# A change to a kernel

A Trainium2 kernel in raw Bass. Each change is traced through the code before it is run; then its result is given, and at the end why.

## The inputs

From the reference program:

~~~python
D_MODEL = 1024
BATCH = 1
SEQ = 256
DEPTH = 2
GRID_W = 64
CTX_LEN = 256
EPS = 1e-6
A_WIDTH = 512
A_CONV = 3
B_HEADS = 4
B_DK = 128
B_DV = 128
B_CONV = 3
B_CHUNK = 64
B_QK = B_HEADS * B_DK
B_VW = B_HEADS * B_DV
IN_EVEN = 3 * A_WIDTH + 2 * B_QK + 2 * B_VW + 4 * B_HEADS
MIX_EVEN = A_WIDTH + B_VW
C_HEADS = 8
C_Q_LORA = 384
C_KV_LORA = 256
C_NOPE = 128
C_ROPE = 64
C_VDIM = 128
C_QBLOCK = 128
IN_ODD = C_Q_LORA + C_KV_LORA + C_ROPE
MIX_ODD = C_HEADS * C_VDIM
ROPE_BASE = 10000.0
P_HEADS = 8
P_NKEYS = 128
P_NEXP = P_NKEYS * P_NKEYS
P_DKEY = 128
P_TOPK = 16
P_BLOCK = 128
N_EVEN = (DEPTH + 1) // 2
N_ODD = DEPTH // 2
kernel_name = 'hybrid_conv_deltanet_mla_peer_dit'
~~~

The reference program's inputs, by name, type and shape:

~~~text
x: float32 [1, 256, 1024]
c: float32 [1, 1024]
ctx: float32 [1, 256, 1024]
c_ctx: float32 [1024]
w_mod: float32 [2, 1024, 6144]
b_mod: float32 [2, 6144]
norm1: float32 [2, 1024]
norm2: float32 [2, 1024]
ev_w_in: float32 [1, 1024, 3600]
ev_a_conv: float32 [1, 3, 512]
ev_qkv_conv: float32 [1, 3, 1536]
ev_a_log: float32 [1, 2, 4]
ev_dt_bias: float32 [1, 2, 4]
ev_o_norm: float32 [1, 128]
ev_w_out: float32 [1, 1024, 1024]
od_w_in: float32 [1, 1024, 704]
od_q_norm: float32 [1, 384]
od_kv_norm: float32 [1, 256]
od_w_uq: float32 [1, 384, 1536]
od_w_ukv: float32 [1, 256, 2048]
od_w_out: float32 [1, 1024, 1024]
p_w_q: float32 [2, 1024, 1024]
p_keys: float32 [2, 8, 2, 128, 64]
p_u: float32 [2, 16384, 1024]
p_v: float32 [2, 16384, 1024]
norm_f: float32 [1024]
~~~

## The kernel

This version passes the check below. Parts that the changes do not touch are left out, as marked.

~~~python
from contextlib import ExitStack
import numpy as np
import concourse.bass as bass
from concourse import mybir
F32 = mybir.dt.float32
U32 = mybir.dt.uint32
ALU = mybir.AluOpType
ACT = mybir.ActivationFunctionType
AX = mybir.AxisListType.X
P = 128
D = 1024
KT = D // P
# ... lines 13 to 20 left out
PH = 8
# ... lines 22 to 39 left out
        self.sem = sem
# ... lines 41 to 46 left out
    def mark(self, ins, event):
        assert self.events[self.done] == event, (self.events[self.done], event)
        self.done += 1
        ins.then_inc(self.sem, 1)
class Steps:
    def __init__(self, eng, sem):
        self.eng, self.sem, self.n = eng, sem, 0
# ... lines 54 to 70 left out
def blank(n):
    for _ in range(n):
        yield
SECOND_CHUNK = 8
def both_chunks(chunk, s):
    def later(q):
        yield from blank(SECOND_CHUNK)
        yield from chunk(q)
# ... lines 79 to 89 left out
def beside(main, rest, part=lambda n: None):
    n = N_COLUMNS
    for i, _ in enumerate(y for y in main if y is not PART):
        for _ in range(2):
# ... lines 94 to 100 left out
def qkv_groups(s, g):
    if s:
        yield from blank(2)
# ... lines 104 to 116 left out
def rest_groups(s, g):
# ... lines 118 to 123 left out
        g.append(("bg", s, j))
        yield
    for t in (2 * s, 2 * s + 1):
# ... lines 127 to 132 stand in the diff
        yield
        for n in ("D", "KK", "QK"):
            g.extend((n, q, d) for d in range(2))
# ... lines 136 to 148 left out
    yield from both_chunks(chunk, s)
    if s == 0:
        g += [("ybT", 0), ("out0", 0, 0), ("out0", 0, 1), ("ybT", 1), ("out0", 1, 0)]
        g += [("ht", "p0", 0, h) for h in range(2)] + [("out0", 1, 1), ("q0a",)]
        g += [("ht", "p0", 1, h) for h in range(2)] + [("s0", 0, 0), ("q0b",), ("q0", 0, 2)]
# ... lines 154 to 160 stand in the diff
        g += [("s0", t, 3) for t in tiles]
    yield from blank(N_COLUMNS)
EARLY_TILES = (0, 1, 2)
# ... lines 164 to 167 left out
FIXED_BANK |= {("sc", HC + i): bank for i, bank in enumerate((0, 1, 2, 3, 1, 2, 2, 3))}
FIXED_BANK |= {("pT", HC + i): bank for i, bank in enumerate((0, 1, 0, 3, 3, 1, 2, 3))}
FIXED_BANK |= {("oT", p): bank for p, bank in enumerate((0, 0, 0, 1))}
FIXED_BANK |= {("s1", 2, 1, p): bank for p, bank in enumerate((1, 2))}
# ... lines 172 to 197 left out
def late_groups(g):
# ... lines 199 to 201 left out
    g += units("sc", 2) + units("pT", 1) + [("s1", 2, 1, p) for p in range(2)] + [("oT", 1)]
    g += units("pT", 2) + units("sc", 3) + [("oT", 2)] + units("pT", 3) + [("oT", 3)]
    g += [("out1", 3, 0), ("out1", 3, 1)] + pair(2, 2) + pair(2, 3)
# ... lines 205 to 210 stand in the diff
    first = [("ht", "m0", t, h) for t in (0, 1) for h in range(2)]
    for stages in (qkv_groups(0, first),):
        whole(stages)
    beside(mixer_groups(0, first), rest_groups(0, first))
    for names in WOVEN:
# ... lines 216 to 221 stand in the diff
    late_groups(second)
    return first + second
MODS = [(0, c) for c in (0, 2, 1, 3, *range(4, 12))] + [(1, c) for c in range(12)]
N_COLUMNS = 4
ROWS = 8
# ... lines 227 to 229 left out
    for _ in stages:
# ... lines 231 to 241 left out
def weight_loads():
    mods = [(("mod", i, c), ("mod", i, c)) for i, c in MODS]
    w_in = w_in_loads()
    loads = mods[:2] + w_in[:1] + mods[2:N_COLUMNS] + w_in[1:]
    places = list(FIRST_PLACES)
    loads += mods[N_COLUMNS:]
    loads += [(("w_out0", 0, c), ("out0", 1, c)) for c in range(2)]
# ... lines 249 to 251 left out
    loads += [(("w_out0", 1, c), ("out0", 3, c), c) for c in range(2)]
    loads += [(("w_q0", 1, c), ("q0", 1, 4 * c + 3), c) for c in range(2)]
    return loads
def build(nc, T, out):
    with ExitStack() as ctx:
        def sb(name, shape, dt=F32):
            return ctx.enter_context(nc.sbuf_tensor(name, shape, dt))
        def sem(name):
            return ctx.enter_context(nc.semaphore(name))
# ... lines 261 to 264 left out
        small = sb("small", [P, 1024])
# ... lines 266 to 289 left out
        mods = nc.dram_tensor("mods", (2, 2, 6, D), F32, kind="Internal").ap()
# ... lines 291 to 311 left out
        def mixer_memory(s):
# ... lines 313 to 332 left out
            if s == 0:
                m |= {"yb": area(15360, 4, 256), "kdK": area(12288, 2, 512), "R": [area(16384, 2, 512), area(5120, 2, 512)],
                      "tmp": [area(18432, 2, 512), area(6144, 2, 512)], "gate": area(19456, D),
                      "rows": area(8192, 2, 512), "modbc": area(0, 2, D), "hT": area(22528, KT, 256),
                      "qT": area(20480, PH, 256), "keys": area(12288, PH, 256), "osq": area(0, 2, 512)}
            else:
                w = lambda at, *shape: area(at, *shape, of=wring)
                m |= {"yb": area(20480, 4, 256), "kdK": w(10752, 2, 512), "R": [w(8192, 2, 512), w(5120, 2, 512)],
                      "tmp": [w(9216, 2, 512), w(6144, 2, 512)], "gate": w(8192, D),
                      "rows": w(9216, 2, 512), "modbc": w(10240, 2, D), "hT": w(8192, KT, 256),
# ... lines 343 to 351 left out
        peer_gate = area(10240, 2, D, of=wring)
# ... lines 353 to 391 left out
        peer_gate1 = area(5120, D, of=wring)
        gain_f = area(4096, D, of=wring)
        final = [area(21504, D), area(22528, D)]
        sT = small[:, 0:16]
        ab = small[:, 16:80].rearrange("p (t c) -> p t c", t=NTOK)
        ssq = small[:, 80:104]
        rstd = small[:, 104:128]
        alog = small[:, 128:136]
        dtb = small[:, 136:144]
        nexpa = small[:, 144:152]
        gdec = small[:, 152:184].rearrange("p (t c) -> p t c", t=NTOK)
        g1 = small[:, 184:216].rearrange("p (t c) -> p t c", t=NTOK)
        g2 = small[:, 216:248].rearrange("p (t c) -> p t c", t=NTOK)
# ... lines 405 to 410 stand in the diff
        def decay_to(d, t):
            at = 8 * d + 4 * (t % 2)
# ... lines 413 to 419 left out
        ossq = small[:, 376:392]
        orst = small[:, 392:408]
        lssq = small[:, 408:416]
        lrst = small[:, 416:424]
        smax = small[:, 424:440]
        nsmax = small[:, 440:456]
        ssum = small[:, 456:472]
        srec = small[:, 472:488]
        new_max, all_max, all_nmax, max_diff, alpha, new_sum, all_sum, all_rec, alpha_rec = (
            small[:, 840 + HC * i:840 + HC * i + HC] for i in range(9))
        sTin = small[:, 488:504]
        eps_col = small[:, 504:505]
        ogain = small[:, 512:640]
        GROUPS = group_names()
        N_FIRST = GROUPS.index(WOVEN[0][0])
        product = Order(sem("product_done"), GROUPS)
# ... lines 436 to 441 stand in the diff
        consts_landed = sem("consts_landed")
        ident_landed = sem("identity_landed")
# ... lines 444 to 449 left out
        bc_names = [("g0", 0), ("g0", 1), ("p0", 0), ("p0", 1), ("keys0", 0), ("keys0", 1),
                    ("m1",), ("lat",), ("g1",), ("p1",), ("keys1",), ("pg0",), ("pg1",), ("nf",)]
        bc_landed = {n: sem("landed_" + "_".join(map(str, n))) for n in bc_names}
        act_steps = sem("act_steps")
        dve_steps = sem("dve_steps")
        norm_events = ([(n, t) for s in range(2) for n in ("m0", "p0") for t in (2 * s, 2 * s + 1)]
# ... lines 456 to 492 left out
        x_ready = Order(sem("x_ready"), [("m0", t) for t in range(NTOK)] + [("p0", t) for t in range(NTOK)]
# ... lines 494 to 540 left out
        def out_bank(pe, name):
            bank, before = place_of[name]
            if before:
                pe.wait_ge(bank_free[bank], before)
            return ps[:, bank, :]
        def in_bank(eng, name):
            eng.wait_ge(product.sem, product.count(name))
            return ps[:, bank_of(name), :]
        def free_bank(ins, name):
            ins.then_inc(bank_free[bank_of(name)], 1)
        def taken(eng, name):
            bank, before = place_of[name]
            eng.wait_ge(bank_free[bank], before + 1)
# ... lines 554 to 569 left out
        def load_weight(sp, name, src):
# ... lines 571 to 575 left out
            sp.dma_start(weight_slot(slot), src).then_inc(w_landed[slot], 16)
# ... lines 577 to 579 left out
        def load_half(sp, i):
# ... lines 581 to 583 left out
            else:
                sp.wait_ge(product.sem, product.count((("out0", 1, 1), ("q0", 0, 3))[i // 2]))
            src = T["ev_w_in"][c][:, 2048 * half:2048 * half + 2048]
            sp.dma_start(half_slot(i), src).then_inc(half_landed[i % 4], 16)
# ... lines 588 to 631 left out
        def norm_act(act, stage, t, dst, first):
            e = ssq_ready.count((stage, t)) - 1
            act.wait_ge(*first)
# ... lines 635 to 637 left out
        def norm_dve(dve, step, stage, t, dst, gain, shift):
# ... lines 639 to 643 left out
            if shift is not None:
                step(last)
                last = nc.vector.tensor_tensor(dst, dst, shift, ALU.add)
            h_ready.mark(last, (stage, t))
        def norm_pe(pe, stage, t, src):
            pe.wait_ge(h_ready.sem, h_ready.count((stage, t)))
            for half in range(2):
                name = ("ht", stage, t, half)
                bank = out_bank(pe, name)
                for j in range(4):
                    c = 4 * half + j
                    last = nc.tensor.transpose(bank[:, j * P:(j + 1) * P], src[:, c * P:(c + 1) * P], const(IDENT))
                product.mark(last, name)
        def norm_take(eng, copy, stage, t, half, slot, dst=None):
            bank = in_bank(eng, ("ht", stage, t, half))
            free_bank(copy((hT if dst is None else dst)[:, 4 * half:4 * half + 4, tok(slot)], bank.rearrange("p (k t) -> p k t", k=4)),
                      ("ht", stage, t, half))
        def norm_scale_dve(dve, t, dst, stage="m0"):
# ... lines 662 to 664 left out
            h_ready.mark(nc.vector.tensor_scalar(dst, x[:, t, :], rstd[:, e:e + 1], None, ALU.mult), (stage, t))
# ... lines 666 to 697 left out
        def residual_half(dve, product_name, stage, t, c, gate, rows):
            cols = slice(512 * c, 512 * c + 512)
            bank = in_bank(dve, (product_name, t, c))
            free_bank(nc.vector.tensor_tensor(rows[:, c, :], bank, gate[:, cols], ALU.mult), (product_name, t, c))
# ... lines 702 to 706 left out
        def wait_stored(eng, n):
            for m in (n - 1, n):
                eng.wait_ge(rows_stored[m % 2], 32 * (m // 2 + 1))
        def mixer_dma(sp, s):
            m = MEM[s]
            last = 2 * s + 1
            if s == 1:
# ... lines 714 to 727 stand in the diff
                sp.wait_ge(h_ready.sem, h_ready.count(("p0", last)))
            else:
# ... lines 730 to 735 stand in the diff
            tiles = (2 * s, 2 * s + 1)
            def take_score(t, j):
                free_bank(copy(m["score"][:, t - 2 * s, 2 * j:2 * j + 2, :],
                               in_bank(act, ("s0", t, j)).rearrange("p (h n) -> p h n", h=2)), ("s0", t, j))
            def chunk(q):
# ... lines 741 to 750 left out
                yield from blank(3)
# ... lines 752 to 769 left out
                yield from blank(4)
# ... lines 771 to 776 left out
                yield from blank(2)
            yield from both_chunks(chunk, s)
            act.wait_ge(s_ready.sem, s_ready.count((2 * s + 1, 1)))
            act.wait_ge(product.sem, product.count(("dS", 2 * s + 1, 1)))
            for i, t in enumerate(tiles):
# ... lines 782 to 787 left out
            def take_yb(t):
                free_bank(copy(m["yb"][:, :, tok(t - tiles[0])], heads(in_bank(act, ("ybT", t)))), ("ybT", t))
            if s == 0:
                yield
                norm = lambda t: norm_act(act, "p0", t, m["hx2"][:, t, :], (x_ready.sem, x_ready.count(("m0", t))))
# ... lines 793 to 796 left out
                norm_take(act, copy, "p0", 0, 0, 0, m["hT"])
                norm(1)
                free_bank(copy(m["qT"][:, 0:2, tok(0)], two_heads(("q0a",))), ("q0a",))
                for half in range(2):
                    norm_take(act, copy, "p0", 1, half, 1, m["hT"])
# ... lines 802 to 806 left out
                        take_score(h % 2, (h - 2) // 2)
                yield
                return
# ... lines 810 to 817 stand in the diff
            yield
            for i, t in enumerate(tiles):
                norm_take(act, copy, "p0", t, 0, i, m["hT"])
                yield
            for _ in range(WEIGHT_STAGES):
                yield
            for h in range(PH):
                free_bank(copy(m["qT"][:, h, :], in_bank(act, ("q0", s, h))[:, 0:256]), ("q0", s, h))
                if h >= 2 and h % 2 == 0:
                    take_score(tiles[0], h // 2 - 1)
                yield
            take_score(tiles[0], 3)
            yield
        def mixer_dve(dve, s):
            V, step = nc.vector, dve_step
            m = MEM[s]
            tiles = (2 * s, 2 * s + 1)
# ... lines 835 to 845 left out
            def chunk(q):
# ... lines 847 to 867 left out
                for d in range(2):
                    taken(dve, ("KK", q, d))
                    b4 = beta[:, unit(q, d), 4 * d:4 * d + 4].unsqueeze(2).broadcast_to((P, HB, HALF))
# ... lines 871 to 972 left out
            yield from both_chunks(chunk, s)
            yield
            for i, t in enumerate(tiles):
# ... lines 976 to 987 left out
            if s == 0:
                dve.wait_ge(bc_landed["g0", s], 16)
                dve.wait_ge(bc_landed["p0", s], 16)
                def residual(t, c):
                    residual_half(dve, "out0", "m0", t, c, m["gate"], m["rows"])
                def norm(t):
                    norm_dve(dve, step, "p0", t, m["hx2"][:, t, :], m["modbc"][:, 1, :], m["modbc"][:, 0, :])
# ... lines 995 to 998 left out
                norm_take(dve, V.tensor_copy, "p0", 0, 1, 0, m["hT"])
# ... lines 1000 to 1003 left out
                first_ranks_dve(RANKS[0:2])
                yield
# ... lines 1006 to 1018 stand in the diff
            yield
            yield
            for i, t in enumerate(tiles):
                norm_take(dve, V.tensor_copy, "p0", t, 1, i, m["hT"])
                yield
            for _ in range(WEIGHT_STAGES):
                yield
            for h in range(PH):
                if h >= 2 and h % 2:
                    take_score(tiles[1], h // 2 - 1)
                yield
            take_score(tiles[1], 3)
            yield
        def accumulate(dst, pairs, first=True, last=True):
# ... lines 1033 to 1038 stand in the diff
            tiles = (2 * s, 2 * s + 1)
            def by_head(name, lhsT, rhs, op=M):
                bank = out_bank(pe, name)
                for h in range(HB):
                    dst = bank[:, h * P:(h + 1) * P]
                    last = (M(dst, lhsT(h), rhs(h), start=True, stop=True) if op is M else TR(dst, lhsT(h), rhs(h)))
# ... lines 1045 to 1047 left out
            def by_block(name, lhsT, rhs, plus=None):
                bank = over_blocks(out_bank(pe, name))
                for u in range(2 * HB):
                    for i in range(2):
                        dst, c = bank[rows_of(i), u, :], rows_of(i)
                        last = M(dst, lhsT[c, u, :], rhs[c, u, :], start=True, stop=plus is None)
                        if plus is not None:
                            last = M(dst, block_ident_(i), plus[c, u, :], start=False, stop=True)
# ... lines 1056 to 1064 left out
            def scores(t, j):
                pe.wait_ge(bc_landed["keys0", s], 16)
# ... lines 1067 to 1074 left out
            def first_scores():
                w = [weights(pe, ("w_out0", s, c)).rearrange("p (k n) -> p k n", k=KT) for c in range(2)]
                pe.wait_ge(ya_ready, 2)
                def from_a(t, c):
                    accumulate(out_bank(pe, ("out0", t, c)), [(m["ya"][:, k, tok(t)], w[c][:, k, :]) for k in range(4)],
                               True, False)
                def from_b(t, c):
                    taken(pe, ("ybT", t))
                    product.mark(accumulate(ps[:, bank_of(("out0", t, c)), :],
                                            [(m["yb"][:, k, tok(t)], w[c][:, 4 + k, :]) for k in range(4)], False, True),
                                 ("out0", t, c))
                def turn_b(t):
                    pe.wait_ge(yb_ready.sem, yb_ready.count(t))
                    by_head(("ybT", t), lambda h: m["oacc"][:, t, h * P:(h + 1) * P], ident, TR)
                def first_queries(t, name):
                    wq = weights(pe, ("w_q0", s, 0)).rearrange("p (k n) -> p k n", k=KT)
                    for half in range(2):
                        taken(pe, ("ht", "p0", t, half))
# ... lines 1093 to 1106 left out
                norm_pe(pe, "p0", 0, m["hx2"][:, 0, :])
# ... lines 1108 to 1202 left out
            yield from both_chunks(chunk, s)
# ... lines 1204 to 1207 left out
                yield
                return
            for i, t in enumerate(tiles):
# ... lines 1211 to 1217 stand in the diff
                taken(pe, ("ybT", t))
                for c in range(2):
                    w = weights(pe, ("w_out0", s, c)).rearrange("p (k n) -> p k n", k=KT)
                    bank = out_bank(pe, ("out0", t, c))
# ... lines 1222 to 1226 left out
                    product.mark(last, ("out0", t, c))
# ... lines 1228 to 1230 left out
            for i, t in enumerate(tiles):
                norm_pe(pe, "p0", t, m["hx2"][:, i, :])
                yield
            for _ in range(WEIGHT_STAGES):
                yield
            for t in tiles:
                for half in range(2):
                    taken(pe, ("ht", "p0", t, half))
            for h in range(PH):
# ... lines 1240 to 1245 left out
                if h >= 2:
                    scores(tiles[h % 2], h // 2 - 1)
                yield
            for t in tiles:
# ... lines 1250 to 1258 left out
        def woven_heads_pe(pe):
            m = MEM[0]
            for names in WOVEN:
                for name in names:
                    if name[0] == "q0":
                        first_query_of_head(pe, name[2])
                        continue
                    t, j = name[1:]
                    bank = out_bank(pe, name)
                    for k in range(2):
                        h = 2 * j + k
                        taken(pe, ("q0", 0, h))
                        last = nc.tensor.matmul(bank[:, 256 * k:256 * k + 256], m["qT"][:, h, tok(t)], m["keys"][:, h, :],
                                                start=True, stop=True)
                    product.mark(last, name)
                yield
        def woven_heads_act(act):
            copy, m = nc.scalar.copy, MEM[0]
            for names in WOVEN:
                for name in names:
                    if name[0] == "q0":
                        free_bank(copy(m["qT"][:, name[2], :], in_bank(act, name)[:, 0:256]), name)
                        continue
                    t, j = name[1:]
                    free_bank(copy(m["score"][:, t, 2 * j:2 * j + 2, :],
                                   in_bank(act, name).rearrange("p (h n) -> p h n", h=2)), name)
                yield
# ... lines 1286 to 1318 left out
        def qkv_pe(pe, s):
            M = nc.tensor.matmul
            h = MEM[s]["hT0"]
            tiles = (2 * s, 2 * s + 1)
# ... lines 1323 to 1376 left out
        def qkv_act(act, s):
# ... lines 1378 to 1382 left out
            if s:
                act.wait_ge(product.sem, product.count(("q0", 0, 7)))
                for i, t in enumerate((2, 3)):
# ... lines 1386 to 1435 left out
        def qkv_dve(dve, s):
# ... lines 1437 to 1443 left out
            if s:
                yield
                for i, t in enumerate((2, 3)):
# ... lines 1447 to 1449 left out
                for t in (2, 3):
                    modulated_dve(dve, s, t)
# ... lines 1452 to 1457 stand in the diff
                                        op0=ALU.mult, op1=ALU.min))
            dve.sem_inc(sp_dve, 1)
# ... lines 1460 to 1484 left out
            step(V.scalar_tensor_tensor(out=gdec[:, at, :], in0=g1[:, at, :], scalar=-1.0,
                                        in1=nexpa.unsqueeze(1).broadcast_to(across), op0=ALU.mult, op1=ALU.mult))
# ... lines 1487 to 1495 left out
        def rest_pe(pe, s):
            h = MEM[s]["hT0"]
            for b in range(4):
                bank = out_bank(pe, ("ga", s, b))
                for i in range(2):
                    w = w_in_block(pe, s, 1 + i, b)
                    last = accumulate(bank[:, 256 * i:256 * i + 256], [(w[:, k, :], h[:, k, :]) for k in range(KT)])
                    if i == 0:
                        yield
                product.mark(last, ("ga", s, b))
                yield
            for j in range(2):
                bank = out_bank(pe, ("bg", s, j))
                for i in range(2):
                    w = w_in_block(pe, s, 0, 2 * j + i)
                    last = accumulate(bank[:, 256 * i:256 * i + 256], [(w[:, k, :], h[:, k, :]) for k in range(KT)])
                    if i == 0:
                        yield
                product.mark(last, ("bg", s, j))
                yield
            for i in range(2):
                t = 2 * s + i
                bank = out_bank(pe, ("z", t))
                for half in range(2):
                    if s == 0:
                        w = weights(pe, ("w_in", 6))[:, 2048 * half:2048 * half + 2048]
                    else:
                        w = half_weights(pe, 6, half)
                    w = w.rearrange("p (k n) -> p k n", k=4)
                    last = accumulate(bank, [(h[:, 4 * half + k, tok(i)], w[:, k, :]) for k in range(4)],
                                      half == 0, half == 1)
                    if half == 0:
                        yield
                product.mark(last, ("z", t))
                yield
        def rest_act(act, s):
            A_, copy = nc.scalar.activation, nc.scalar.copy
            m = MEM[s]
            def scaled(b):
                taken(act, ("ga", s, b))
                xa_conv.mark(A_(m["ya"][:, b, :], m["u"][:, b % 2, :], ACT.Copy, scale=conv_w[:, b, 1:2]), (s, b))
            for b in range(4):
                yield
                if b >= 2:
                    taken(act, ("ga", s, b - 2))
                gate_taken.mark(copy(m["cg"][:, b % 2, :], in_bank(act, ("ga", s, b))[:, 0:256]), (s, b))
                if b >= 1:
                    scaled(b - 1)
                yield
            yield
            scaled(3)
            yield
            yield from blank(2)
            for t in (2 * s, 2 * s + 1):
                yield
                free_bank(A_(m["z"][:, t % 2, :], in_bank(act, ("z", t)), ACT.Silu), ("z", t))
                yield
# ... lines 1553 to 1616 left out
        def mod_dve(dve, n):
# ... lines 1618 to 1620 left out
            row = mod_row[n % ROWS]
            V.tensor_tensor(row, ps[:, 6 + n % 2, 0:P], row, ALU.add).then_inc(mod_taken, 1)
# ... lines 1623 to 1644 left out
        def first_block(block):
            @block.sync
            def _(sp):
# ... lines 1648 to 1657 left out
                sp.dma_start(small[:, 672:800], T["w_ab"]).then_inc(w_ab_landed, 16)
# ... lines 1659 to 1676 left out
            def _(pool):
# ... lines 1678 to 1686 left out
                pool.dma_start(alog, T["a_log"].partition_broadcast(P)).then_inc(consts_landed, 16)
                pool.dma_start(dtb, T["dt_bias"].partition_broadcast(P)).then_inc(consts_landed, 16)
                pool.dma_start(ogain, T["o_norm"].partition_broadcast(P)).then_inc(consts_landed, 16)
# ... lines 1690 to 1735 left out
            def _(pe):
# ... lines 1737 to 1747 left out
                first = first_half_pe(pe)
# ... lines 1749 to 1796 left out
        for n, (gk, slot) in enumerate(RING_SLOT.items()):
# ... lines 1798 to 1832 left out
        def head_act(act, G, par, rank_next, between=lambda: None):
            act.wait_ge(ranked, G + 1)
            for j in range(len(groups_of(G))):
                if j in STAGE_AT:
                    between()
# ... lines 1838 to 1856 left out
            else:
                nc.vector.tensor_tensor(by_banks(place), by_banks(place), straight_sum(T_), ALU.add).then_inc(peer_straight, 1)
            dve.wait_ge(peer_straight, T_ + 1)
# ... lines 1860 to 1866 stand in the diff
            else:
                dve.wait_ge(product.sem, product.count(("q1", 3, 3)))
            for i in range(2):
# ... lines 1870 to 1898 left out
        def head_pe(pe, G, between=lambda: None):
            for j, ks in enumerate(groups_of(G)):
                if j in STAGE_AT:
                    between()
# ... lines 1903 to 1920 left out
        def rank_dve(G, par):
# ... lines 1922 to 1933 left out
            step(*[V.max_index(top_idx[:, p, 8:16], top_val[:, p, 8:16], left) for p, _, left in both],
                 V.tensor_tensor(square, top_val[:, 0, :].unsqueeze(2).broadcast_to((P, TOPK, TOPK)),
# ... lines 1936 to 1951 left out
            step(V.tensor_tensor(onehot[:, :, :, :], iota16[:, :].unsqueeze(1).unsqueeze(1).broadcast_to(across),
                                 pos_ab[:, :, :].unsqueeze(3).broadcast_to(across), ALU.is_equal))
            yield
            step(V.tensor_tensor(onehot[:, :, :, :], onehot[:, :, :, :],
                                 top_idx[:, :, :].unsqueeze(2).broadcast_to(across), ALU.mult))
# ... lines 1957 to 1974 left out
        def rank_steps(rank, first, last):
            for _ in range(first, last):
                next(rank)
        def head_dve(dve, G, place, rank_next, rank_after, between=lambda starts: None, sum_before=lambda: None):
            for k in range(TOPK):
# ... lines 1980 to 1987 left out
                if k % GRP == GRP - 1:
                    between(k // GRP in STAGE_AT)
                else:
                    between(False)
# ... lines 1992 to 1999 left out
        def heads_dve(dve, heads, between=lambda starts: None, at_head=lambda G: None):
            first, last = heads[0] // PH, heads[-1] // PH
            ranks = {G: RANKS[G] for G in heads}
            for G in heads:
                T_ = G // PH
                at_head(G)
                head_dve(dve, G, tile_place(T_), ranks.get(G + 1), ranks.get(G + 2), between,
                         (lambda: tile_sum_dve(dve, T_ - 1, tile_place(T_ - 1))) if T_ > first and G % PH == 0
# ... lines 2008 to 2012 left out
            return hx2[:, T_, :] if T_ < NTOK else hx2_1[T_ - 2]
        def first_ranks_dve(ranks):
# ... lines 2015 to 2026 stand in the diff
        def weave(stages):
            return lambda: next(stages, None)
        def behind(*parts):
            yield
            for stages in parts:
                yield from stages
        def in_turn(*parts):
            for stages in parts:
                yield from stages
        def by_part(stages):
# ... lines 2037 to 2039 left out
            def between(starts):
# ... lines 2041 to 2046 left out
            return between
        EARLY_AT = (2 * PH + 1, 3 * PH + 1)
        def weave_at(G):
            return sum(G >= first for first in EARLY_AT)
        def load_late(sp, name, dst, src):
            sp.dma_start(dst, src).then_inc(late_landed[name], 16)
# ... lines 2053 to 2093 left out
        def rope(dve, dst, src, t, nh, tmp, last_read=None):
# ... lines 2095 to 2161 left out
        def early_pe(pe, tiles):
            sums_copied(pe, max(tiles))
            for t in tiles:
                if t == 0:
                    pe.wait_ge(bc_landed["m1",], 32)
# ... lines 2167 to 2186 left out
        def early_act(act, tiles):
            copy = nc.scalar.copy
            for t in tiles:
                if t == 0:
                    free_bank(copy(small[:, 800:832], in_bank(act, ("mcol",))[:, 0:32]), ("mcol",))
                norm_act(act, "m1", t, xn[t], (x_ready.sem, x_ready.count(("p0", max(t, 1)))))
# ... lines 2193 to 2211 left out
        def early_dve(dve, tiles):
            dve.wait_ge(bc_landed["lat",], 48)
# ... lines 2214 to 2315 left out
        def part_act(act):
            copy = nc.scalar.copy
            yield from blank(BLANK_QUERIES + 1)
# ... lines 2319 to 2339 left out
        def part_dve(dve, head_now):
            V = nc.vector
            yield from blank(BLANK_QUERIES)
            rope_queries(dve, 2)
            yield from blank(4)
# ... lines 2345 to 2359 left out
        def sums_and_mixer(block):
            table = T["experts0"]
            @block.sync
            def _(sp):
# ... lines 2364 to 2370 left out
                sp.dma_start(lat_gain[:, 0:QL], T["q_norm"].partition_broadcast(P)).then_inc(bc_landed["lat",], 16)
                sp.dma_start(lat_gain[:, QL:QL + KVL], T["kv_norm"].partition_broadcast(P)).then_inc(bc_landed["lat",], 16)
                sp.dma_start(rope_cs, T["rope"]).then_inc(bc_landed["lat",], 16)
                wait_stored(sp, len(MODS) - 1)
                for s in range(2):
                    sp.dma_start(mod_rows1[16 * s:16 * s + 16], mods[1, s, 0:2].rearrange("v (k p) -> (v k) p", p=P)).then_inc(
                        bc_landed["m1",], 16)
# ... lines 2378 to 2382 left out
            @block.gpsimd
            def _(pool):
# ... lines 2385 to 2391 stand in the diff
                    if G % PH == PH - 1:
# ... lines 2393 to 2399 stand in the diff
            @block.vector
            def _(dve):
                head = [0]
                weaves = [by_part(behind(woven_heads_dve(dve), qkv_dve(dve, 1), rest_dve(dve, 1), mixer_dve(dve, 1))),
                          by_part(behind(early_dve(dve, (0, 1)))), by_part(behind(early_dve(dve, (2,)), part_dve(dve, lambda: head[0])))]
# ... lines 2405 to 2414 left out
        def unit_scores_pe(pe, p):
# ... lines 2416 to 2418 left out
            for i, u in enumerate(pair_of(p)):
# ... lines 2420 to 2445 left out
        def unit_outputs_pe(pe, p):
            bank = out_bank(pe, ("oT", p))
            for i, u in enumerate(pair_of(p)):
# ... lines 2449 to 2456 left out
        def second_block(block):
            @block.sync
            def _(sp):
# ... lines 2460 to 2467 left out
                sp.dma_start(keys1, T["keys1"]).then_inc(bc_landed["keys1",], 16)
# ... lines 2469 to 2474 left out
            def _(pool):
                pool.wait_ge(x_ready.sem, x_ready.count(("p0", 3)))
                pool.dma_start(shift_p1, mods[1, 1, 3].partition_broadcast(P)).then_inc(bc_landed["p1",], 16)
                pool.dma_start(scale_p1, mods[1, 1, 4].partition_broadcast(P)).then_inc(bc_landed["p1",], 16)
                pool.wait_ge(product.sem, product.count(("qrT", 2)))
                pool.dma_start(gate1, mods[1, 1, 2].partition_broadcast(P)).then_inc(bc_landed["g1",], 16)
            @block.scalar
            def _(act):
# ... lines 2483 to 2486 left out
                norm_act(act, "m1", 3, xn[3], (x_ready.sem, x_ready.count(("p0", 3))))
# ... lines 2488 to 2525 left out
            def _(dve):
# ... lines 2527 to 2559 left out
                dve.wait_ge(bc_landed["g1",], 16)
                for c in range(2):
                    residual_half(dve, "out1", "m1", 2, c, gate1, rows1[2])
                dve.wait_ge(bc_landed["p1",], 32)
# ... lines 2564 to 2673 left out
        def s1_pe(pe, t, j):
            pe.wait_ge(bc_landed["keys1",], 16)
# ... lines 2676 to 2692 left out
        def late_pe(pe):
# ... lines 2694 to 2727 left out
            yield from blank(2)
# ... lines 2729 to 2735 left out
            yield
            for j in range(4):
                q1_pe(pe, 3, j)
# ... lines 2739 to 2744 stand in the diff
            yield
            yield
            for u in pair_of(2):
# ... lines 2748 to 2762 left out
            yield from blank(7)
# ... lines 2764 to 2772 left out
            yield
            for j in range(4):
                q1_take(act, copy, 3, j)
# ... lines 2776 to 2781 stand in the diff
            yield PART
            unit_scale_dve(dve, HC + 3)
            yield
# ... lines 2785 to 2811 left out
            yield from blank(2)
# ... lines 2813 to 2817 left out
            yield from blank(3)
# ... lines 2819 to 2826 left out
            yield from blank(2)
# ... lines 2828 to 2831 left out
        def last_sums(block):
            tiles, G0 = (2, 3), 4 * PH
# ... lines 2834 to 2838 left out
            def _(act):
                between = weave(behind(late_act(act)))
                for G in range(G0, 6 * PH):
                    head_act(act, G, G % 2, G < 6 * PH - 1, between)
# ... lines 2843 to 2846 left out
                nc.scalar.activation(small[:, 505:506], eps_col, ACT.Sqrt)
                norm_act(act, "f", 3, final[1], (x_ready.sem, x_ready.count(("p1", 3))))
            @block.tensor
            def _(pe):
                between = weave(late_pe(pe))
                for G in range(G0, 6 * PH):
                    head_pe(pe, G, between)
            @block.vector
            def _(dve):
                def at_head(G):
# ... lines 2857 to 2863 stand in the diff
            @block.sync
            def _(sp):
# ... lines 2866 to 2873 stand in the diff
                sp.wait_ge(stored, 32)
        with nc.Block() as block:
            for part in (first_block, sums_and_mixer, second_block, last_sums):
# ... lines 2877 to 2894 left out
def kernel(**inputs):
    import concourse.bacc as bacc
    from concourse.bass_utils import run_bass_kernel_spmd
# ... lines 2898 to 2914 left out
    arrays = {
# ... lines 2916 to 2930 left out
        "norm_f": a["norm_f"], "consts": consts, "iota16": iota, "rope": rope,
    }
    nc = bacc.Bacc("TRN2", target_bir_lowering=False, num_devices=1, dynamic_dma_scratch_size=8192)
    feed, T = {}, {}
    for name, v in arrays.items():
        feed[f"in_{name}"] = np.ascontiguousarray(v)
        T[name] = nc.dram_tensor(f"in_{name}", v.shape, F32, kind="ExternalInput").ap()
# ... lines 2938 to 2941 left out
~~~

## The check

Each version is built for the chip and then run in the instruction-level simulator with its race detector on. The run must end, and the outputs must be finite and agree with the reference within bounds. A version can fail by a data race, a semaphore race, a deadlock, NaN or inf, wrong values, a read of memory that it has not written, or a refusal by the build. The simulator fills memory that was never written with NaN and refuses most reads of bytes that still belong to an earlier tile.

## Change 1, to the kernel above

~~~diff
--- before.py
+++ after.py
@@ -127,6 +127,8 @@
         yield
         g.append(("z", t))
         yield
+def spread_names(row, i):
+    return [("spread", row, i, c) for c in range(2)]
 def mixer_groups(s, g):
     tiles = (2 * s, 2 * s + 1)
     def chunk(q):
@@ -154,7 +156,9 @@
         for h in range(3, WOVEN_FROM):
             g += [("q0", 0, h), ("s0", h % 2, (h - 2) // 2)]
     else:
-        g += [("ybT", t) for t in tiles] + [("out0", t, c) for t in tiles for c in range(2)]
+        g += [("ybT", t) for t in tiles]
+        g += spread_names("g0", 0) + spread_names("p0", 0) + spread_names("p0", 1)
+        g += [("out0", t, c) for t in tiles for c in range(2)]
         g += [("ht", "p0", t, h) for t in tiles for h in range(2)]
         for h in range(PH):
             g += [("q0", s, h)] + ([("s0", tiles[h % 2], h // 2 - 1)] if h >= 2 else [])
@@ -205,6 +209,7 @@
     g += [("ht", "p1", 3, h) for h in range(2)]
     for j in range(4):
         g += pair(3, j)
+    g += spread_names("pg1", 0) + spread_names("nf", 0)
 WOVEN_FROM = 6
 WOVEN = [[("q0", 0, 6)], [("q0", 0, 7), ("s0", 0, 2)], [("s0", 1, 2), ("s0", 0, 3)], [("s0", 1, 3)]]
 def group_names():
@@ -216,6 +221,8 @@
         first += names
     for stages in (qkv_groups(1, first), rest_groups(1, first), mixer_groups(1, first)):
         whole(stages)
+    for i in range(2):
+        first += spread_names("pg0", i)
     second = []
     early_groups(second)
     attention_groups(second)
@@ -405,6 +412,7 @@
         beta = small[:, 248:280].rearrange("p (t c) -> p t c", t=NTOK)
         mod_columns = small[:, 640:672].rearrange("p (v k s) -> p v k s", v=2, k=KT)
         w_ab = small[:, 672:800].rearrange("p (k n) -> p k n", k=KT)
+        ones_row = small[0:1, 672:800]
         mod_columns1 = small[:, 800:832].rearrange("p (s v k) -> p s v k", s=2, v=2)
         def expo(s):
             return small[:, 280 + 48 * s:328 + 48 * s]
@@ -436,6 +444,7 @@
         bank_free = [sem(f"bank_free{b}") for b in range(NBANK)]
         w_landed = [sem(f"w_landed{i}") for i in range(4)]
         w_ab_landed = sem("w_ab_landed")
+        ones_ready = sem("ones_row_ready")
         first_w_landed = sem("first_w_in_half_landed")
         half_landed = [sem(f"half_landed{i}") for i in range(4)]
         x_landed = sem("x_landed")
@@ -714,14 +723,17 @@
                 sp.wait_ge(product.sem, product.count(("dS", 3, 1)))
                 sp.wait_ge(s_ready.sem, s_ready.count((3, 1)))
                 sp.wait_ge(osq_ready.sem, osq_ready.count(3))
+            if s == 1:
+                sp.dma_start(m["gate"][0:1, :], mods[0, s, 2:3]).then_inc(bc_landed["g0", s], 16)
+                sp.dma_start(m["modbc"][0:1], mods[0, s, 3:5].unsqueeze(0)).then_inc(bc_landed["p0", s], 16)
             for c in range(2):
                 load_weight(sp, ("w_out0", s, c), T["ev_w_out"][c])
-            wait_stored(sp, 5)
-            sp.dma_start(m["gate"], mods[0, s, 2].partition_broadcast(P)).then_inc(bc_landed["g0", s], 16)
             if s == 0:
+                wait_stored(sp, 5)
+                sp.dma_start(m["gate"], mods[0, s, 2].partition_broadcast(P)).then_inc(bc_landed["g0", s], 16)
                 sp.wait_ge(osq_ready.sem, osq_ready.count(1))
-            wait_stored(sp, 9)
-            sp.dma_start(m["modbc"], mods[0, s, 3:5].partition_broadcast(P)).then_inc(bc_landed["p0", s], 16)
+                wait_stored(sp, 9)
+                sp.dma_start(m["modbc"], mods[0, s, 3:5].partition_broadcast(P)).then_inc(bc_landed["p0", s], 16)
             for c in range(2):
                 load_weight(sp, ("w_q0", s, c), T["w_q0"][c])
             if s == 1:
@@ -730,6 +742,7 @@
                 sp.wait_ge(osq_ready.sem, osq_ready.count(1))
             sp.dma_start(m["keys"], T["keys"][0]).then_inc(bc_landed["keys0", s], 16)
         WEIGHT_STAGES = 5
+        ROW_STAGES = 5
         def mixer_act(act, s):
             A_, copy = nc.scalar.activation, nc.scalar.copy
             m = MEM[s]
@@ -810,8 +823,13 @@
             for t in tiles:
                 take_yb(t)
             yield
-            for _ in range(WEIGHT_STAGES + 8):
-                yield
+            yield from blank(WEIGHT_STAGES - 3)
+            spread_act(act, "g0", 0, m["gate"])
+            yield
+            for i in range(2):
+                spread_act(act, "p0", i, m["modbc"][:, i, :])
+                yield
+            yield from blank(8)
             for i, t in enumerate(tiles):
                 norm_act(act, "p0", t, m["hx2"][:, i, :], (x_ready.sem, x_ready.count(("m0", tiles[1]))))
             yield
@@ -1006,13 +1024,14 @@
                 return
             for _ in range(WEIGHT_STAGES):
                 yield
-            dve.wait_ge(bc_landed["g0", s], 16)
+            spread(dve, "g0", 0)
             for t in tiles:
                 for c in range(2):
                     yield
                     residual_half(dve, "out0", "m0", t, c, m["gate"], m["rows"])
                     yield
-            dve.wait_ge(bc_landed["p0", s], 16)
+            for i in range(2):
+                spread(dve, "p0", i)
             for i, t in enumerate(tiles):
                 norm_dve(dve, step, "p0", t, m["hx2"][:, i, :], m["modbc"][:, 1, :], m["modbc"][:, 0, :])
                 yield PART
@@ -1033,6 +1052,18 @@
             for i, (l, r) in enumerate(pairs):
                 ins = nc.tensor.matmul(dst, l, r, start=first and i == 0, stop=last and i == len(pairs) - 1)
             return ins
+        def spread_pe(pe, row, i, landed, src):
+            pe.wait_ge(ones_ready, 1)
+            pe.wait_ge(landed, 16)
+            for c, name in enumerate(spread_names(row, i)):
+                bank = out_bank(pe, name)
+                product.mark(nc.tensor.matmul(bank, ones_row, src[0:1, 512 * c:512 * c + 512], start=True, stop=True), name)
+        def spread_act(act, row, i, dst):
+            for c, name in enumerate(spread_names(row, i)):
+                free_bank(nc.scalar.copy(dst[:, 512 * c:512 * c + 512], in_bank(act, name)), name)
+        def spread(eng, row, i):
+            for name in spread_names(row, i):
+                taken(eng, name)
         def mixer_pe(pe, s):
             M, TR = nc.tensor.matmul, nc.tensor.transpose
             m = MEM[s]
@@ -1211,7 +1242,11 @@
                 pe.wait_ge(yb_ready.sem, yb_ready.count(t))
                 by_head(("ybT", t), lambda h: m["oacc"][:, i, h * P:(h + 1) * P], ident, TR)
             yield
-            for _ in range(WEIGHT_STAGES):
+            yield from blank(WEIGHT_STAGES - 3)
+            spread_pe(pe, "g0", 0, bc_landed["g0", s], m["gate"])
+            yield
+            for i in range(2):
+                spread_pe(pe, "p0", i, bc_landed["p0", s], m["modbc"][:, i, :])
                 yield
             pe.wait_ge(ya_ready, 2 * s + 2)
             for i, t in enumerate(tiles):
@@ -1452,6 +1487,8 @@
                     yield PART
                 yield
             free_bank(V.tensor_copy(small[:, 16 + 32 * s:48 + 32 * s], in_bank(dve, ("ab", s))[:, 0:32]), ("ab", s))
+            if s:
+                V.memset(ones_row, 1.0).then_inc(ones_ready, 1)
             taken(dve, ("ab", s))
             step(V.tensor_tensor(g1[:, at, :], ab[:, at, 0:8], dtb.unsqueeze(1).broadcast_to(across), ALU.add))
             step(V.scalar_tensor_tensor(out=g2[:, at, :], in0=g1[:, at, :], scalar=-1.0, in1=g1[:, at, :],
@@ -1860,7 +1897,7 @@
         def last_gate(T_):
             return peer_gate1 if T_ == 5 else peer_gate[:, 1, :]
         def crossed_residual_dve(dve, T_, t):
-            dve.wait_ge(bc_landed[f"pg{T_ // 5}",], 16 if T_ == 5 else 32)
+            spread(dve, f"pg{T_ // 5}", 0 if T_ == 5 else 1)
             dve.wait_ge(slot_free, (T_ + 1) * SLOTS - TOPK + SINGLES_FROM + RING)
             if T_ == 3:
                 dve.wait_ge(product.sem, product.count(("o", HC // 2 - 1)))
@@ -2015,12 +2052,22 @@
             rank_steps(ranks[0], 0, RANK_STEPS)
             rank_steps(ranks[1], 0, RANK_EARLY)
         def peer_gate_dma(sp):
-            for s in range(2):
-                sp.dma_start(peer_gate[:, s, :], mods[0, s, 5].partition_broadcast(P)).then_inc(bc_landed["pg0",], 16)
+            sp.dma_start(peer_gate[0:1], mods[0, :, 5].unsqueeze(0)).then_inc(bc_landed["pg0",], 16)
+        def peer_gates_pe(pe):
+            yield from blank(ROW_STAGES)
+            for i in range(2):
+                spread_pe(pe, "pg0", i, bc_landed["pg0",], peer_gate[:, i, :])
+                yield
+        def peer_gates_act(act):
+            yield from blank(ROW_STAGES)
+            for i in range(2):
+                spread_act(act, "pg0", i, peer_gate[:, i, :])
+                yield
         def peer_residual_dve(dve, layer, t):
             place = tile_place(t + 2 * layer)
             gate = peer_gate1 if layer else peer_gate[:, t // 2, :]
-            dve.wait_ge(bc_landed[f"pg{layer}",], 16 if layer else 32)
+            for i in range(1 if layer else 2):
+                spread(dve, f"pg{layer}", i)
             gated.mark(nc.vector.tensor_tensor(place, place, gate, ALU.mult), (layer, t))
             dve.wait_ge(gated.sem, gated.count((layer, t)))
             x_ready.mark(nc.vector.tensor_tensor(x[:, t, :], x[:, t, :], place, ALU.add), (f"p{layer}", t))
@@ -2385,7 +2432,8 @@
                 sums_of_heads_pool(pool, range(4 * PH), table)
             @block.scalar
             def _(act):
-                between = [weave(behind(woven_heads_act(act), qkv_act(act, 1), rest_act(act, 1), mixer_act(act, 1))),
+                between = [weave(behind(woven_heads_act(act), qkv_act(act, 1), rest_act(act, 1), mixer_act(act, 1),
+                                        peer_gates_act(act))),
                            weave(behind(early_act(act, (0, 1)))), weave(behind(early_act(act, (2,)), part_act(act)))]
                 for G in range(4 * PH):
                     head_act(act, G, G % 2, G < 4 * PH - 1, between[weave_at(G)])
@@ -2393,7 +2441,8 @@
                         tile_sum_act(act, G // PH, tile_place(G // PH))
             @block.tensor
             def _(pe):
-                between = [weave(in_turn(woven_heads_pe(pe), qkv_pe(pe, 1), rest_pe(pe, 1), mixer_pe(pe, 1))),
+                between = [weave(in_turn(woven_heads_pe(pe), qkv_pe(pe, 1), rest_pe(pe, 1), mixer_pe(pe, 1),
+                                         peer_gates_pe(pe))),
                            weave(early_pe(pe, (0, 1))), weave(in_turn(early_pe(pe, (2,)), part_pe(pe)))]
                 for G in range(4 * PH):
                     head_pe(pe, G, between[weave_at(G)])
@@ -2739,6 +2788,10 @@
                 yield
                 s1_pe(pe, 3, j)
                 yield
+            spread_pe(pe, "pg1", 0, bc_landed["pg1",], peer_gate1)
+            yield
+            spread_pe(pe, "nf", 0, bc_landed["nf",], gain_f)
+            yield
         def late_act(act):
             copy = nc.scalar.copy
             unit_exp_act(act, HC + 3)
@@ -2776,6 +2829,10 @@
                 yield
                 s1_take(act, copy, 3, j)
                 yield
+            spread_act(act, "pg1", 0, peer_gate1)
+            yield
+            spread_act(act, "nf", 0, gain_f)
+            yield
         def late_dve(dve):
             unit_outputs_dve(dve, 0)
             unit_scale_dve(dve, HC + 2)
@@ -2857,7 +2914,7 @@
                     if G == 6 * PH - 2:
                         peer_residual_dve(dve, 1, 2)
                     if G == 6 * PH - 1:
-                        dve.wait_ge(bc_landed["nf",], 16)
+                        spread(dve, "nf", 0)
                         norm_dve(dve, dve_step, "f", 2, final[0], gain_f, None)
                 heads_dve(dve, range(G0, 6 * PH), by_part(behind(late_dve(dve))), at_head)
                 norm_dve(dve, dve_step, "f", 3, final[1], gain_f, None)
@@ -2866,8 +2923,8 @@
                 sp.wait_ge(product.sem, product.count(("out1", 3, 0)))
                 load_late(sp, "q1_2", w_q1[2], T["w_q1_2"])
                 sp.wait_ge(product.sem, product.count(("out1", 3, 1)))
-                sp.dma_start(peer_gate1, mods[1, 1, 5].partition_broadcast(P)).then_inc(bc_landed["pg1",], 16)
-                sp.dma_start(gain_f, T["norm_f"].partition_broadcast(P)).then_inc(bc_landed["nf",], 16)
+                sp.dma_start(peer_gate1[0:1, :], mods[1, 1, 5:6]).then_inc(bc_landed["pg1",], 16)
+                sp.dma_start(gain_f[0:1, :], T["norm_f"].unsqueeze(0)).then_inc(bc_landed["nf",], 16)
                 for i, t in enumerate(tiles):
                     sp.wait_ge(h_ready.sem, h_ready.count(("f", t)))
                     sp.dma_start(out[tok(i), :], final[i]).then_inc(stored, 16)
~~~

### Trace

1. Hunks in order.
- `spread_names`: two names per row, one per 512 columns.
- `mixer_groups`, s=1: six names between `ybT` and `out0`.
- End of the late groups: `pg1`, `nf`.
- `group_names`: four `pg0` names after the s=1 mixer.
- `ones_row = small[0:1, 672:800]`, inside `w_ab`. New semaphore `ones_ready`.
- `mixer_dma`, s=1: one-row loads of `gate` and `modbc`, issued before the weights; `wait_stored(5)` and `wait_stored(9)` now only for s=0.
- `mixer_act`, `mixer_dve`, `mixer_pe`: blanks partly replaced by spreads; DVE waits become `spread`.
- New helpers, and a DVE memset of the ones.
- `pg0` becomes one DMA of two rows, with new PE and ACT generators.
- `late_pe`, `late_act`: `pg1` and `nf`. The last SP block loads single rows.

2. Shapes. `m["gate"][0:1, :]` is (1, 1024) and `mods[0, s, 2:3]` is (1, 1024). `m["modbc"][0:1]` is (1, 2, 1024), and `mods[0, s, 3:5].unsqueeze(0)` matches. `peer_gate[0:1]` is (1, 2, 1024), like `mods[0, :, 5].unsqueeze(0)`. `norm_f`, formerly passed to `partition_broadcast`, becomes (1, 1024). All are plain fp32 copies from the SP queue.

3. The matmul. `ones_row` is [1,128], `src[0:1, 512*c:512*c+512]` is [1,512], and the output is `ps[:, bank, :]`, [128,512] fp32. Contraction is 1, both operands start at partition 0, and the output is exactly one 2 KiB bank, the limit in the Trainium skill's PSUM page. `start=True` clears the bank's bits and overwrites. Each output is 1.0 times the row element, so values are kept.

4. Is the ones row written over live weights? `w_ab` is read by PE for ("ab",0) and ("ab",1). With s=1 DVE first runs the copy behind `in_bank(dve, ("ab", s))`, which waits for that product, then `V.memset(ones_row, 1.0).then_inc(ones_ready, 1)`. The PE reads have completed. The w_ab DMA precedes those products. Every `spread_pe` waits `ones_ready >= 1`, and the only increment is under `if s:`. Columns 672:800 meet neither 640:672, 800:832 nor 840 onward. Small's omitted definitions cannot be checked.

5. Removed store waits. For s=1 the loads read mods[0,1,2..4], once guarded by waits 5 and 9. `MODS` holds (0,0),(0,2),(0,1),(0,3),(0,4)...; entries through index 5 cover columns 0..3071, rows 0 to 2, and through 9 cover rows 3 and 4. The s=0 call on SP still waits both values before its own loads; SP keeps that order and the first block precedes this one. The increments of 32 per entry fit one store per s, though the storing lines are left out.

6. Moving the loads ahead of `w_out0`. For s=1 `gate` is wring 8192..9216, exactly `R[0]`; `modbc` is 10240..12288 and overlaps `kdK` at 10752..11776. The DMAs come after `product.count(("dS", 3, 1))`, `s_ready.count((3, 1))` and `osq_ready.count(3)`, which end the chunk work. `rows` and `tmp` at 9216..10240 are untouched. The skipped weight-slot waits concern weight slots; their lines are hidden. Nothing printed shows a user of the gate bytes left after the three waits.

7. Can ACT's copy overwrite the row while PE reads it? For c=0 ACT writes dst[:, 0:512] after `in_bank` saw product c=0. PE's next matmul reads columns 512..1023, disjoint. For c=1 ACT waits for its product. On partitions 1..127, ACT's write follows product, which follows landed, which follows SP's waits. DVE waits `taken`, so it reads a filled row block.

8. PE order against the list, s=1: ybT 2, ybT 3, g0 c0, g0 c1, p0 row 0 twice, p0 row 1 twice, out0 from tile 2. This matches `mixer_groups`. Stage counts: PE had 5 yields, now 2+1+2=5. ACT had 13, now 2+1+2+8=13. DVE keeps 5. ACT takes g0 in the stage where PE emits it, give or take the leading yield of `behind`. `out0` may need a bank held by a spread; ACT frees it on that product without needing DVE.

9. Semaphore values. `bc_landed` g0 and p0 for s=1 get 16, pg0 gets 16 from one DMA, pg1 and nf 16 each, and each wait is 16. `taken` waits `before + 1`; a later tenant cannot free before PE has waited for the same value, so different increments cannot meet it. The old 32 waits on pg0 are gone in both `crossed_residual_dve` and `peer_residual_dve`.

10. `peer_gate` lies on `modbc`. In s=1 `sp.wait_ge(h_ready.sem, h_ready.count(("p0", last)))` stands in `mixer_dma`; DVE has then read `modbc`, having waited for ACT's spread. Where `peer_gate_dma` is called is left out, but its position is unchanged. Its new writes on partitions 1..127 come later than before.

11. Do the added first-weave stages fit? `weave` returns `next(stages, None)`, and `weave_at` changes at G=17. PE and ACT gain 5+2=7 stages. If not exhausted by G=17, `pg0` would be dropped and the next product mark would break `Order.mark`'s assertion. Rank work for G=16 is started up to two heads ahead and needs ("s0",2,0), so the mixer's query loop must be well along by about G=14. Its remaining stages plus 7 must fit until G=17. `STAGE_AT`, `GRP` and the qkv stage count are left out, so this stays open.

12. Could DVE wait for `pg0` before PE can reach it? The residual of tile 0 already needed the DMA that follows the s=1 norms; the early weave beginning at G=17 uses its result. If the residual is placed there, the stages precede it by program order. The exact call is hidden, so the same margin applies.

13. Late part. Names follow `pair(3, j)`, and `late_pe` adds pg1 and then nf after `s1_pe(pe, 3, j)`; ACT matches. Scores of tile 3 are needed for ranks of G=40, so those stages should finish near G=38..39 at the latest, leaving most of eight heads before `peer_residual_dve(dve, 1, 2)` at G=46. The SP loads wait only for ("out1",3,1), earlier. `gain_f` is at 4096..5120 and `peer_gate1` at 5120..6144, bytes the former DMA filled at the same point.

14. Weighing. Names, shapes, counts, memory reuse and PE order hold in the printed lines. The riskiest new access is the memset over `w_ab`, closed by `in_bank(dve, ("ab", s))` ahead of it. The leftover doubt is the stage budget before G=17, which would show as a builder assertion or a hang. The forecast is a pass.

Verdict before the run: it passes the check (chance of passing: 72 in 100).

### Result

The version passed the check. It also gave the right result on a Trainium2 chip.

## Why change 1 passed

A near version failed with a semaphore race:

~~~text
SemaphoreRace: PE (I-10509) waits for semaphore $140 landed_p0_1 >= 16, which can be met by SP (I-3559) (incremented it to 16) and also by SP (I-3560) (incremented it to 32): on hardware the wait may pass after either.
~~~

From that version to this one:

~~~diff
--- before.py
+++ after.py
@@ -726,6 +726,5 @@
             if s == 1:
                 sp.dma_start(m["gate"][0:1, :], mods[0, s, 2:3]).then_inc(bc_landed["g0", s], 16)
-                for i in range(2):
-                    sp.dma_start(m["modbc"][0:1, i, :], mods[0, s, 3 + i:4 + i]).then_inc(bc_landed["p0", s], 16)
+                sp.dma_start(m["modbc"][0:1], mods[0, s, 3:5].unsqueeze(0)).then_inc(bc_landed["p0", s], 16)
             for c in range(2):
                 load_weight(sp, ("w_out0", s, c), T["ev_w_out"][c])
@@ -1056,5 +1055,5 @@
         def spread_pe(pe, row, i, landed, src):
             pe.wait_ge(ones_ready, 1)
-            pe.wait_ge(landed, 16 * (i + 1))
+            pe.wait_ge(landed, 16)
             for c, name in enumerate(spread_names(row, i)):
                 bank = out_bank(pe, name)
@@ -2054,6 +2053,5 @@
             rank_steps(ranks[1], 0, RANK_EARLY)
         def peer_gate_dma(sp):
-            for s in range(2):
-                sp.dma_start(peer_gate[0:1, s, :], mods[0, s, 5:6]).then_inc(bc_landed["pg0",], 16)
+            sp.dma_start(peer_gate[0:1], mods[0, :, 5].unsqueeze(0)).then_inc(bc_landed["pg0",], 16)
         def peer_gates_pe(pe):
             yield from blank(ROW_STAGES)
~~~

The easiest place to break was the row's landing semaphore. In the near version, `for i in range(2):` issued two DMAs into `m["modbc"][0:1, i, :]`, both incrementing `bc_landed["p0", s]`, and `spread_pe` waited `16 * (i + 1)`. For i = 0 that wait is 16. The message names this pair for `landed_p0_1`: I-3559 incremented it to 16 and I-3560 to 32, and on hardware the wait may pass after either. The Trainium skill's DMA page gives the rule: when two DMAs in flight share one semaphore, early engine completions of the later can fill the count of the earlier, so a wait for the first proves nothing about its row.

This version issues one DMA, `sp.dma_start(m["modbc"][0:1], mods[0, s, 3:5].unsqueeze(0))`, so 16 is the full count and both rows have landed when `pe.wait_ge(landed, 16)` passes. `peer_gate_dma` had the same two-DMA form on `bc_landed["pg0",]` and received the same cure; its race was likely too, though the message names only p0. The g0, pg1 and nf rows each have a single 16 from one DMA.

The ones row holds because the memset follows `in_bank(dve, ("ab", s))`, which proves PE's reads of `w_ab` done.

The trace in hindsight. Step 9 decided it: one DMA, one 16, one wait of 16 per row semaphore. It counted correctly but did not say why two DMAs would have been unsafe. Step 10 says DVE had read `modbc` "having waited for ACT's spread", which the `taken` waits support. Steps 11 and 12 rested on the left-out `STAGE_AT`, `GRP` and call of `peer_residual_dve` for tile 0; the pass settles that the stages fit and nothing deadlocks. Step 13's "near G=38..39" is an estimate, also unprinted. Steps 5 and 6 leaned on hidden storing lines and hidden users of the ring; the simulator's pass and the correct chip result agree with them, without proving every schedule.

To carry over. When a load is split into pieces that increment one DMA semaphore, check every wait below the full total: with the pieces in flight together, a partial count does not say which piece landed.
